# A change to a kernel

A Trainium2 kernel in Tile for eight cores. Each change is traced through the code before it is run; then its result is given, and at the end why.

## The inputs

From the reference program:

~~~python
D_MODEL = 2048
BATCH = 1
SEQ = 256
DEPTH = 1
N_HEADS_TOTAL = 16
HEAD_DIM = D_MODEL // N_HEADS_TOTAL
SWA_HEADS = 6
SWA_KV_HEADS = 2
SWA_GROUP = SWA_HEADS // SWA_KV_HEADS
WINDOW = 128
MOBA_HEADS = 4
MOBA_BLOCK = 256
MOBA_TOPK = 3
MOBA_Q_CHUNK = 64
DIFF_HEADS = 6
DIFF_QK_DIM = HEAD_DIM // 2
DIFF_V_DIM = HEAD_DIM
DIFF_Q_BLOCK = 128
MIX_WIDTH = (SWA_HEADS + MOBA_HEADS) * HEAD_DIM + DIFF_HEADS * DIFF_V_DIM
IN_SPLITS = (SWA_HEADS * HEAD_DIM, SWA_KV_HEADS * HEAD_DIM, SWA_KV_HEADS * HEAD_DIM,
             MOBA_HEADS * HEAD_DIM, MOBA_HEADS * HEAD_DIM, MOBA_HEADS * HEAD_DIM,
             DIFF_HEADS * 2 * DIFF_QK_DIM, DIFF_HEADS * 2 * DIFF_QK_DIM, DIFF_HEADS * DIFF_V_DIM)
IN_WIDTH = sum(IN_SPLITS)
IN_OFFSETS = tuple(int(o) for o in np.cumsum(IN_SPLITS)[:-1])
REL_BUCKETS = 32
REL_EXACT = REL_BUCKETS // 2
REL_MAX_DIST = 128
N_GROUPS = 4
EXPERTS_PER_GROUP = 8
N_EXPERTS = N_GROUPS * EXPERTS_PER_GROUP
TOP_E = 2
D_EXPERT = 512
def setup_float32(seed: int = 0) -> dict:
    key = jax.random.key(0)
    ks = jax.random.split(key, 24)
    def nrm(k, shape, scale):
        return jax.random.normal(k, shape, jnp.float32) * scale
    return {
        'x': nrm(ks[0], (BATCH, SEQ, D_MODEL), 1.0),
        'p': nrm(ks[1], (DEPTH, BATCH, SEQ, PLE_DIM), 1.0),
        'rel_bias': nrm(ks[2], (REL_BUCKETS, N_HEADS_TOTAL), 0.5),
        'g_final': 1.0 + nrm(ks[3], (D_MODEL,), 0.05),
        'g_mix': 1.0 + nrm(ks[4], (DEPTH, D_MODEL), 0.05),
        'w_in': nrm(ks[5], (DEPTH, D_MODEL, IN_WIDTH), D_MODEL ** -0.5),
        'swa_sinks': nrm(ks[6], (DEPTH, SWA_HEADS), 0.5),
        'lam_q1': nrm(ks[7], (DEPTH, DIFF_QK_DIM), 0.1),
        'lam_k1': nrm(ks[8], (DEPTH, DIFF_QK_DIM), 0.1),
        'lam_q2': nrm(ks[9], (DEPTH, DIFF_QK_DIM), 0.1),
        'lam_k2': nrm(ks[10], (DEPTH, DIFF_QK_DIM), 0.1),
        'diff_subln': 1.0 + nrm(ks[11], (DEPTH, DIFF_V_DIM), 0.05),
        'w_out': nrm(ks[12], (DEPTH, MIX_WIDTH, D_MODEL), MIX_WIDTH ** -0.5),
        'g_ffn': 1.0 + nrm(ks[13], (DEPTH, D_MODEL), 0.05),
        'w_group': nrm(ks[14], (DEPTH, D_MODEL, N_GROUPS), D_MODEL ** -0.5),
        'w_expert': nrm(ks[15], (DEPTH, D_MODEL, N_EXPERTS), D_MODEL ** -0.5),
        'w1': nrm(ks[16], (DEPTH, N_EXPERTS, D_MODEL, D_EXPERT), D_MODEL ** -0.5),
        'w3': nrm(ks[17], (DEPTH, N_EXPERTS, D_MODEL, D_EXPERT), D_MODEL ** -0.5),
        'w2': nrm(ks[18], (DEPTH, N_EXPERTS, D_EXPERT, D_MODEL), D_EXPERT ** -0.5),
        'g_ple': 1.0 + nrm(ks[19], (DEPTH, D_MODEL), 0.05),
        'w_ple_gate': nrm(ks[20], (DEPTH, D_MODEL, D_MODEL), D_MODEL ** -0.5),
        'w_ple_proj': nrm(ks[21], (DEPTH, PLE_DIM, D_MODEL), PLE_DIM ** -0.5),
    }
def setup_float32(seed=0):
    import zlib
    import numpy as np
    out = dict(_drawn_inputs(seed))
    spreads = {}
    factors = {'swa_sinks': 8.0, 'lam_q2': 4.545, 'lam_k2': 8.0, 'g_ple': 7.002}
    for name, (base, spread) in spreads.items():
        noise = np.random.default_rng([zlib.crc32(name.encode()), seed]).standard_normal(out[name].shape)
        drawn = base * np.exp(spread * noise) if base else spread * noise
        out[name] = __import__('jax').numpy.asarray(drawn.astype(out[name].dtype))
    for name, factor in factors.items():
        out[name] = (out[name] * factor).astype(out[name].dtype)
    return out
def setup_inputs():
    return {k: jnp.asarray(v).astype(jnp.bfloat16) for k, v in setup_float32(0).items()}
~~~

## The kernel

This version passes the check below. Parts that the changes do not touch are left out, as marked.

~~~python
from contextlib import ExitStack, contextmanager
import ml_dtypes
import numpy as np
from concourse import mybir
import concourse.bass as bass
from concourse.libnrt import PhysicalAddress, get_dma_mask_from_physical, logical_to_physical_core_id
A8 = ("core_a", "core_b", "hbm")
BF = mybir.dt.bfloat16
F32 = mybir.dt.float32
U32 = mybir.dt.uint32
AF = mybir.ActivationFunctionType
OP = mybir.AluOpType
AX = mybir.AxisListType
GROUPS = [list(range(8))]
KB = 1024
EPS = 1e-6
NEG = -1e30
C = 64
def input_shard_spec():
    return {
        "w1": (None, A8, None, None),
        "w3": (None, A8, None, None),
        "w2": (None, A8, None, None),
        "w_out": (None, None, A8),
        "w_ple_gate": (None, None, A8),
        "w_ple_proj": (None, None, A8),
        "w_group": (None, A8, None),
        "w_expert": (None, A8, None),
    }
def _bucket(n):
    n = np.maximum(n, 0)
    nf = np.maximum(n, 1).astype(np.float32)
    large = 16 + (np.log(nf / np.float32(16)) / np.float32(np.log(8.0)) * np.float32(16)).astype(np.int32)
    return np.where(n < 16, n, np.minimum(large, 31))
def _tables():
    ct = np.zeros((8, 128, 12), np.float32)
    for c in range(8):
        diff, swa = c >= 5, c < 3
        if diff:
            ct[c, :64, 0] = 64 ** -0.5
            ct[c, 64:, 1] = 64 ** -0.5
        else:
            ct[c, :, 0] = 128 ** -0.5
        ct[c, :, 2] = 1.0 if diff else 0.0
        ct[c, :, 3] = 0.0 if diff else 1.0
        ct[c, :, 4] = 0.8 if diff else 0.0
        ct[c, :, 5] = 1.0 if swa else 0.0
        ct[c, :, 6] = 0.0 if swa else NEG
        ct[c, :, 10] = c
        for t in range(2):
            ct[c, :, 8 + t] = t * 128 + np.arange(128) - 32 * c
    oh = np.zeros((2, 33, 384), np.float32)
    for kind in range(2):
        for m in range(384):
            dist = 255 - m
            ok = dist >= 0 and (kind == 0 or dist < 128)
            if ok:
                oh[kind, int(_bucket(np.array(dist))), m] = 1.0
            else:
                oh[kind, 32, m] = NEG
    cst = np.zeros((128, 448), np.float32)
    cst[:, 320:448] = np.eye(128)[::-1]
    cst[:, 0:128] = np.eye(128)
    cst[:, 128:256] = np.triu(np.ones((128, 128)), 1)
    cst[:, 256:320] = np.arange(64)[None]
    b = ml_dtypes.bfloat16
    return ct, oh.astype(b), cst.astype(b)
def kernel(tc, ins, outs):
    nc = tc.nc
    V, S, G, T = nc.vector, nc.scalar, nc.gpsimd, nc.tensor
# ... lines 71 to 77 left out
    dr = es.enter_context(tc.tile_pool(name="dr", bufs=1, space=bass.MemoryType.DRAM))
    nm = [0]
    def at(off, shape, dt, name):
        return sb.tile(shape, dt, name=name, offset=off)
    class Bump:
        def __init__(self, lo, hi):
            self.o, self.hi = lo, hi
        def __call__(self, shape, dt, name):
            n = int(np.prod(shape[1:])) * (2 if dt == BF else 4)
            o = self.o
            self.o += (n + 31) // 32 * 32
            assert self.o <= self.hi, (name, self.o, self.hi)
            return at(o, shape, dt, name)
    def bank(shape, name, dt=F32):
        return ps.tile(shape, dt, name=name, tag="b")
    keep = Bump(160 * KB, 179 * KB)
    early = Bump(179 * KB, 206 * KB)
    e3r = Bump(96 * KB, 128 * KB)
    w2r = Bump(128 * KB, 160 * KB)
    bulk_hist = []
    DEPTH = 3
    def bulk(out, in_, pace=DEPTH):
        i = nc.sync.dma_start(out=out, in_=in_)
        if len(bulk_hist) >= pace:
            tc.add_manual_dep(
                i.ins, bulk_hist[-pace].ins.name,
                mybir.DependencyInfo(mybir.DependencyClass.Sync, mybir.DependencyReason.DATA),
                reason="pace bulk loads",
            )
        if bulk_hist:
            tc.add_manual_dep(
                i.ins, bulk_hist[-1].ins.name,
                mybir.DependencyInfo(mybir.DependencyClass.NoSync, mybir.DependencyReason.DATA),
                reason="order bulk loads",
            )
        bulk_hist.append(i)
        return i
# ... lines 115 to 121 left out
    for t in range(2):
        bulk(x_sb[:, t, :], xv[:, t, :])
    pid = nc.sync.partition_id()
    pid_g = nc.gpsimd.partition_id()
    pid_v = nc.vector.partition_id()
    def ge(p, n):
        return (p + (8 - n)) // 8
    g3, g4, g5, g6, g7 = [ge(pid, n) for n in (3, 4, 5, 6, 7)]
    bnd = lambda e, hi: e.with_bounds(min_val=0, max_val=hi)
    snap = lambda e, hi: nc.sync.snap(bnd(e, hi), min_val=0, max_val=hi)
    q_off = snap(pid * 256 + g3 * 512 + g5 * 1024, 5120 - 256)
    k_off = snap(g3 * 1024 + g4 * 256 + g5 * 1536 + g6 * 256 + g7 * 256 + 768, 5120 - 256)
# ... lines 134 to 139 left out
    for k4 in range(4):
        for j, off in enumerate((q_off, k_off, v_off)):
            bulk(win[:, k4 * 4:k4 * 4 + 4, j * 256:j * 256 + 256], wv[:, k4 * 4:k4 * 4 + 4, bass.ds(off, 256)])
    wov = ins["w_out"][0].rearrange("(k p) n -> p k n", p=128)
    for k8 in range(2):
        bulk(wout[:, k8 * 8:k8 * 8 + 8, :], wov[:, k8 * 8:k8 * 8 + 8, :])
    cst = keep([128, 448], BF, "cst")
    S.dma_start(out=cst[:], in_=cst_d[:, :])
    g16 = early([16, 3, 128], BF, "g16")
    S.dma_start(out=g16[:, 0, :], in_=ins["g_mix"][0].rearrange("(k p) -> k p", p=128))
    oh = early([33, 384], BF, "oh")
    isw = nc.gpsimd.snap(bnd(1 - ge(pid_g, 3), 1), min_val=0, max_val=1)
    G.dma_start(out=oh[:], in_=oh_d[bass.ds(isw, 1)].rearrange("o p c -> p (o c)"))
    rb = keep([33, 2], BF, "rb")
    V.memset(rb[:], 1.0)
    G.dma_start(out=rb[0:32, :], in_=ins["rel_bias"][:, bass.ds(pid_g * 2, 2)])
    ct = keep([128, 12], F32, "ct")
    G.dma_start(out=ct[:], in_=ct_d[bass.ds(pid_g, 1)].rearrange("o p c -> p (o c)"))
    sinks = keep([128, 2], BF, "sinks")
    smin = nc.gpsimd.snap(bnd(pid_g * 2 - (ge(pid_g, 3) + ge(pid_g, 4) + ge(pid_g, 5) + ge(pid_g, 6) + ge(pid_g, 7)) * 2, 4), min_val=0, max_val=4)
    G.dma_start(out=sinks[:], in_=ins["swa_sinks"][0, bass.ds(smin, 2)].partition_broadcast(128))
    lamt = early([128, 4, 64], BF, "lamt")
    for i, n in enumerate(("lam_q1", "lam_k1", "lam_q2", "lam_k2")):
        G.dma_start(out=lamt[:, i, :], in_=ins[n][0].partition_broadcast(128))
    subg = keep([128, 1], BF, "subg")
    G.dma_start(out=subg[:], in_=ins["diff_subln"][0].rearrange("(p o) -> p o", o=1))
    for i, n in ((1, "g_ffn"), (2, "g_ple")):
        G.dma_start(out=g16[:, i, :], in_=ins[n][0].rearrange("(k p) -> k p", p=128))
    xsl_off = keep.o
    keep.o += 1024
    ident = cst[:, 0:128]
    tri = cst[:, 128:256]
    iotab = cst[:, 256:320]
    flip = cst[:, 320:448]
    onesb = keep([128, 128], BF, "onesb")
    V.memset(onesb[:], 1.0)
    onesf = early([128, 128], F32, "onesf")
    V.memset(onesf[:], 1.0)
    mhalf = keep([128, 4], F32, "mhalf")
    V.memset(mhalf[:], -0.5)
    warm = keep([128, 2], F32, "warm")
    S.activation(warm[:, 0:1], mhalf[:, 0:1], AF.Exp)
    identft = keep([128, 128], F32, "identf")
    V.tensor_copy(identft[:], ident)
    identf = identft[:]
    iotat = keep([128, 64], F32, "iotaf")
# ... lines 186 to 189 left out
    gmixf, gfff = gallf[:, 0, :], gallf[:, 1, :]
    def gvec(lo, hi):
        gtp = bank([128, 3, 16], "gtp0", BF)
        for i in range(lo, hi):
            T.transpose(gtp[:, i, :], g16[:, i, :], cst[0:16, 0:16])
        V.tensor_copy(gall[:, lo:hi, :], gtp[:, lo:hi, :])
        V.tensor_copy(gallf[:, lo:hi, :], gall[:, lo:hi, :])
    gvec(0, 1)
    def rsqrt(out, in_, n, name):
        V.tensor_scalar(out, in_, 1.0 / n, EPS, OP.mult, OP.add)
        G.tensor_tensor(out, out, mhalf[:, 0:out.shape[1]], OP.pow)
    for k4 in range(4):
        tp = bank([128, 4, 256], "tp", BF)
        for t in range(2):
            for kk in range(4):
                T.transpose(tp[:, kk, t * 128:t * 128 + 128], x_sb[:, t, (k4 * 4 + kk) * 128:(k4 * 4 + kk) * 128 + 128], ident)
        if k4 % 2 == 0:
            V.tensor_tensor(
                xT[:, k4 * 4:k4 * 4 + 4, :], tp[:],
                gmix[:, k4 * 4:k4 * 4 + 4].unsqueeze(2).to_broadcast([128, 4, 256]), OP.mult)
        else:
            for kk in range(4):
                S.activation(xT[:, k4 * 4 + kk, :], tp[:, kk, :], AF.Copy, scale=gmixf[:, k4 * 4 + kk:k4 * 4 + kk + 1])
    bps = bank([2, 384], "bps")
    T.matmul(bps[:], rb[:], oh[:], start=True, stop=True)
    brow = early([2, 384], BF, "brow")
    V.tensor_copy(brow[:], bps[:])
    bdram = dr.tile([2, 384], BF, name="bdram")
    G.dma_start(out=bdram[:], in_=brow[:])
    Bt = early([128, 2, 256], BF, "Bt")
    bap = bdram[:]
    G.dma_start(out=Bt[:], in_=bass.AP(tensor=bap.tensor, offset=bap.offset, ap=[[1, 128], [384, 2], [1, 256]]))
    wr = keep([128, 2, 36], BF, "wr")
    G.dma_start(out=wr[:, :, 0:4], in_=ins["w_group"][0].rearrange("(k p) n -> p k n", p=128))
    G.dma_start(out=wr[:, :, 4:36], in_=ins["w_expert"][0].rearrange("(k p) n -> p k n", p=128))
# ... lines 225 to 232 left out
    def proj(k4):
        for j, dst in ((0, qp), (1, kp)):
            for h in range(2):
                for k in range(k4 * 4, k4 * 4 + 4):
                    T.matmul(dst[:, h, :], win[:, k, j * 256 + h * 128:j * 256 + h * 128 + 128], xT[:, k, :],
                             start=(k == 0 and h == 0), stop=(k == 15), skip_group_check=True)
        for t in range(2):
            for k in range(k4 * 4, k4 * 4 + 4):
                T.matmul(vp[:, t, :], xT[:, k, t * 128:t * 128 + 128], win[:, k, 512:768],
                         start=(k == 0 and t == 0), stop=(k == 15), skip_group_check=True)
# ... lines 243 to 279 left out
    for t in range(2):
        n = 128 * (t + 1)
        for h in range(2):
# ... lines 283 to 289 left out
            P = early([128, 2, n], BF, f"P{t}{h}")
# ... lines 291 to 306 left out
    def gather(dsts):
        with tc.collective(replica_groups=GROUPS, shared_outs=dsts, sems=len(dsts)) as cc:
            def send(i, src):
                inc = cc.remote_dma_broadcast_einops(dsts[i], src, remote_sem=cc.sems[i], repeat="R p f -> S p R f")
                cc.wait_inc(cc.sems[i], inc, acquire=[dsts[i]])
            yield send
    def warmup(n, src, name):
        wt = bank([128, 256], "warm")
        for i in range(n):
            T.matmul(wt[:], ident, src, start=True, stop=True)
    hc = lambda ap: ap.rearrange("p (h c) -> p h c", h=2)
    yall = yallt
    with gather([yall[:, t] for t in range(2)]) as send:
        for t in range(2):
# ... lines 321 to 323 left out
            for h in range(2):
                P = Pt[t, h]
# ... lines 326 to 342 left out
            for h in range(2):
# ... lines 344 to 346 left out
                V.scalar_tensor_tensor(yf[:, i, :], pv[:, h, 0, :], rc[:, o:o + 1], yf[:, i, :], OP.mult, OP.add)
                S.activation(junk[:, 0:128], yf[:, i, :], AF.Square, accum_out=ssy[:, i:i + 1])
            i2 = slice(t * 2, t * 2 + 2)
            rsqrt(fy[:, i2], ssy[:, i2], 128, "fy")
            V.tensor_scalar(fy[:, i2], fy[:, i2], ct[:, 2:3], ct[:, 3:4], OP.mult, OP.add)
            V.tensor_tensor(yn[:, i2, :], yf[:, i2, :], fy[:, i2].unsqueeze(2).to_broadcast([128, 2, 128]), OP.mult)
            ytp = bank([128, 2, 128], "ytp", BF)
            for h in range(2):
                T.transpose(ytp[:, h, :], yn[:, t * 2 + h, :], ident)
            S.activation(ysend[:, t, :], ytp[:].rearrange("p a b -> p (a b)"), AF.Copy, scale=gs[:, 0:1])
            send(t, ysend[:, t, :])
# ... lines 358 to 360 left out
    hT = keep([128, 2, 256], F32, "hT")
    hall = at(179 * KB, [128, 2, 8, 166], F32, "hall")
    with gather([hall[:, t] for t in range(2)]) as send:
        for t in range(2):
            hp = bank([128, 256], "hp")
# ... lines 366 to 369 left out
            S.copy(hsend[:, t, 0:128].bitcast(BF), hs[:, t, :])
            S.activation(junk[:, 0:256], hs[:, t, :], AF.Square, accum_out=hsend[:, t, 164:165])
            htp = bank([128, 2, 128], "htp")
            for dt_ in range(2):
# ... lines 374 to 383 left out
def _moe(s):
    tc, nc, ins, outs = s["tc"], s["nc"], s["ins"], s["outs"]
    V, S, G, T = s["V"], s["S"], s["G"], s["T"]
    at, Bump, bank, bulk, gather, rsqrt = s["at"], s["Bump"], s["bank"], s["bulk"], s["gather"], s["rsqrt"]
    ident, identf, tri, onesb, junk, iota, iotab = s["ident"], s["identf"], s["tri"], s["onesb"], s["junk"], s["iotat"], s["iotab"]
    pid_v, hall, ct = s["pid_v"], s["hall"], s["ct"]
    gff, gfff, gpl, gplf = s["gff"], s["gfff"], s["gpl"], s["gallf"][:, 2, :]
    keep, mhalf = s["keep"], s["mhalf"]
    e1r = Bump(32 * KB, 64 * KB)
    e2r = Bump(64 * KB, 96 * KB)
    late = Bump(179 * KB, 206 * KB)
    w1s = [at(e * 32 * KB, [128, 16, 512], BF, f"w1_{e}") for e in range(4)]
    w3s = [at(e * 32 * KB + 16 * KB, [128, 16, 512], BF, f"w3_{e}") for e in range(4)]
    WB = (512, 512, 512, 256, 256)
    DB = (0, 512, 1024, 1536, 1792)
    NB = len(WB)
    w2c = [at(o * KB, [128, 4, 4, w], BF, f"w2_{j}") for j, (o, w) in enumerate(zip((128, 144, 0, 16, 24), WB))]
    w1v = ins["w1"][0].rearrange("e (k p) f -> e p k f", p=128)
    w3v = ins["w3"][0].rearrange("e (k p) f -> e p k f", p=128)
    w2v = ins["w2"][0].rearrange("e (k p) d -> e p k d", p=128)
    for e in range(4):
        for t, v in ((w1s[e], w1v), (w3s[e], w3v)):
            for q in range(4):
                bulk(t[:, q * 4:q * 4 + 4, :], v[e, :, q * 4:q * 4 + 4, :])
    w2m = ins["w2"][0].rearrange("e (k p) d -> p (e k) d", p=128)
    def load_w2(j):
        w = WB[j]
        n = 512 // w if j < NB - 1 else 1
        for e in range(0, 4, n):
            bulk(w2c[j][:, e:e + n, :, :].rearrange("p e k d -> p (e k) d"), w2m[:, e * 4:e * 4 + n * 4, DB[j]:DB[j] + w],
                 3 if j < NB - 1 else (3, 4, 4, 5)[e])
    new = keep
    hallb = hall[:, :, :, 0:128].bitcast(BF)
    late.o += 10624
    sm = new([128, 2, 37], F32, "sm")
    for t in range(2):
        V.tensor_reduce(sm[:, t, :], hall[:, t, :, 128:165].rearrange("p r n -> p n r"), AX.X, OP.add)
    rs = new([128, 2], F32, "rs")
    rsqrt(rs[:], sm[:, :, 36], 2048, "rs")
    u = late([128, 2, 8, 256], BF, "u")
    for t in range(2):
        S.activation(u[:, t], hallb[:, t], AF.Copy, scale=rs[:, t:t + 1])
    lg = new([128, 2, 36], F32, "lg")
    V.tensor_tensor(lg[:], sm[:, :, 0:36], rs[:].unsqueeze(2).to_broadcast([128, 2, 36]), OP.mult)
    gl = new([128, 2, 8], F32, "gl")
    V.memset(gl[:], -3e38)
# ... lines 430 to 437 left out
    goh = new([128, 2, 4], F32, "goh")
    V.tensor_tensor(goh[:], iota[:, 0:4].unsqueeze(1).to_broadcast([128, 2, 4]), gif[:].unsqueeze(2).to_broadcast([128, 2, 4]), OP.is_equal)
    gneg = new([128, 2, 4], F32, "gneg")
    V.tensor_scalar(gneg[:], goh[:], -1.0, 1e30, OP.add, OP.mult)
    em = new([128, 2, 4, 8], F32, "em")
    ev = lg[:, :, 4:36].rearrange("p t (g e) -> p t g e", g=4)
    for t in range(2):
        V.tensor_tensor(em[:, t], ev[:, t], goh[:, t, :].unsqueeze(2).to_broadcast([128, 4, 8]), OP.mult)
        V.tensor_tensor(em[:, t], em[:, t], gneg[:, t, :].unsqueeze(2).to_broadcast([128, 4, 8]), OP.add)
    et = new([128, 2, 8], F32, "et")
    ei = new([128, 2, 8], U32, "ei")
# ... lines 449 to 454 left out
    for t in range(2):
        V.tensor_tensor(oh1[:, t], iota[:, 0:32].unsqueeze(1).to_broadcast([128, 2, 32]), eif[:, t, :].unsqueeze(2).to_broadcast([128, 2, 32]), OP.is_equal)
    A = new([128, 2, 32], BF, "Amat")
    V.tensor_tensor(A[:], oh1[:, :, 0, :], oh1[:, :, 1, :], OP.add)
    spin = bank([128, 256], "spin")
    for i in range(36):
        T.matmul(spin[:], onesb[:], hallb[:, 0, i % 8, :], start=True, stop=True)
    pp = bank([128, 2, 32], "posp")
    T.matmul(pp[:, 0, :], tri, A[:, 0, :], start=True, stop=True)
    T.matmul(pp[:, 1, :], onesb[:], A[:, 0, :], start=True, stop=False)
    T.matmul(pp[:, 1, :], tri, A[:, 1, :], start=False, stop=True)
    pl = new([128, 2, 4], F32, "pl")
    lo = pid_v * 4
    V.scalar_tensor_tensor(pl[:], A[:, :, bass.ds(lo, 4)], -1000.0, pp[:, :, bass.ds(lo, 4)], OP.mult, OP.add)
    V.tensor_scalar(pl[:], pl[:], 1000.0, None, OP.add)
    D = new([128, 2, 4, C], BF, "D")
    for t in range(2):
        V.tensor_tensor(D[:, t], iota[:].unsqueeze(1).to_broadcast([128, 4, C]), pl[:, t, :].unsqueeze(2).to_broadcast([128, 4, C]), OP.is_equal)
    cnt = bank([128, 32], "cnt")
    for t in range(2):
        T.matmul(cnt[:], onesb[:], A[:, t, :], start=(t == 0), stop=(t == 1))
    most = new([128, 1], F32, "most")
    V.tensor_reduce(most[:], cnt[:, bass.ds(lo, 4)], AX.X, OP.max)
    over = new([128, 2], mybir.dt.int32, "over")
    V.tensor_scalar(over[:, 0:1], most[:], float(-C), 0.0, OP.add, OP.max)
    V.tensor_copy(over[:, 1:2], ct[:, 10:11])
    xg = late([128, 16, 4 * C], BF, "xg")
    uf = u[:].rearrange("p t r d -> p t (r d)")
    for k2 in range(8):
# ... lines 484 to 488 left out
        if k2 % 2 == 0:
            V.tensor_tensor(xg[:, k2 * 2:k2 * 2 + 2, :], xp[:], gff[:, k2 * 2:k2 * 2 + 2].unsqueeze(2).to_broadcast([128, 2, 256]), OP.mult)
        else:
            for kk in range(2):
                S.activation(xg[:, k2 * 2 + kk, :], xp[:, kk, :], AF.Copy, scale=gfff[:, k2 * 2 + kk:k2 * 2 + kk + 1])
    gd = new([128, 2, 4], F32, "gd")
    V.tensor_tensor(gd[:], lg[:, :, 0:4], gt[:, :, 0:1].to_broadcast([128, 2, 4]), OP.subtract)
    S.activation(gd[:], gd[:], AF.Exp)
    gw = new([128, 2], F32, "gw")
    V.tensor_reduce(gw[:], gd[:], AX.X, OP.add)
    V.reciprocal(gw[:], gw[:])
    e2 = new([128, 2], F32, "e2")
    V.tensor_tensor(e2[:], et[:, :, 1], et[:, :, 0], OP.subtract)
    S.activation(e2[:], e2[:], AF.Exp)
    w12 = new([128, 2, 2], F32, "w12")
    V.tensor_scalar(w12[:, :, 0], e2[:], 1.0, None, OP.add)
    V.reciprocal(w12[:, :, 0], w12[:, :, 0])
    V.tensor_tensor(w12[:, :, 0], w12[:, :, 0], gw[:], OP.mult)
    V.tensor_tensor(w12[:, :, 1], w12[:, :, 0], e2[:], OP.mult)
    gl4 = new([128, 2, 4], F32, "gl4")
    for t in range(2):
        V.tensor_scalar(gl4[:, t], oh1[:, t, 0, bass.ds(lo, 4)], w12[:, t, 0:1], None, OP.mult)
        V.scalar_tensor_tensor(gl4[:, t], oh1[:, t, 1, bass.ds(lo, 4)], w12[:, t, 1:2], gl4[:, t], OP.mult, OP.add)
    Gm = new([128, 2, 4, C], BF, "Gm")
    for t in range(2):
        V.tensor_tensor(Gm[:, t], D[:, t], gl4[:, t].unsqueeze(2).to_broadcast([128, 4, C]), OP.mult)
    wg = at(179 * KB, [128, 16, 256], BF, "wg")
    wgs = e2r([128, 16, 256], BF, "wgs")
    gfin = e2r([128, 256], BF, "gfin")
    wgv = ins["w_ple_gate"][0].rearrange("(k p) n -> p k n", p=128)
    def load_wg(lo, hi, pace=3):
        bulk(wg[:, lo:hi, :], wgv[:, lo:hi, :], pace)
    def scale_wg(lo, hi):
        for k in range(lo, hi, 4):
            V.tensor_tensor(wgs[:, k:k + 2, :], wg[:, k:k + 2, :], gpl[:, k:k + 2].unsqueeze(2).to_broadcast([128, 2, 256]), OP.mult)
            for i in range(k + 2, k + 4):
                S.activation(wgs[:, i, :], wg[:, i, :], AF.Copy, scale=gplf[:, i:i + 1])
    for j in range(2):
        load_w2(j)
    load_wg(0, 8)
    load_w2(2)
    for j in range(3, NB):
        load_w2(j)
    load_wg(8, 12, 5)
    load_wg(12, 16, 4)
    bulk(gfin[:], ins["g_final"][bass.ds(s["pid"] * 256, 256)].partition_broadcast(128), 3)
    pT = e2r([128, 2, 256], BF, "pT")
    ple_in = []
    def load_ple():
        pn = at(32 * KB, [128, 2, 256], BF, "pn")
        wpp = at(33 * KB, [128, 2, 256], BF, "wpp")
        nc.sync.dma_start(out=pn[:], in_=ins["p"][0, 0].rearrange("(t p) d -> p t d", p=128))
        nc.sync.dma_start(out=wpp[:], in_=ins["w_ple_proj"][0].rearrange("(k p) n -> p k n", p=128))
        ple_in.extend((pn, wpp))
    def ple_a():
        pn = ple_in[0]
        ptp = bank([128, 2, 256], "ptp", BF)
        for k in range(2):
            for t in range(2):
                T.transpose(ptp[:, k, t * 128:t * 128 + 128], pn[:, t, k * 128:k * 128 + 128], ident)
        V.tensor_scalar(pT[:], ptp[:], 0.5, None, OP.mult)
    def ple_b():
        prp = bank([128, 2, 256], "prp")
        hnp.append(prp)
        for t in range(2):
            for k in range(2):
                T.matmul(prp[:, t, :], pT[:, k, t * 128:t * 128 + 128], ple_in[1][:, k, :], start=(k == 0), stop=(k == 1))
# ... lines 556 to 559 left out
    for e in range(4):
# ... lines 561 to 571 left out
        if e == 0:
            GT = new([128, 2, 256], BF, "GT")
            gp = bank([128, 2, 256], "gp", BF)
            for pr in range(2):
                for t in range(2):
                    T.transpose(gp[:, pr, t * 128:t * 128 + 128], Gm[:, t, pr * 2:pr * 2 + 2, :].rearrange("p e c -> p (e c)"), ident)
            V.tensor_copy(GT[:], gp[:])
            sel = new([128, 2, 32], BF, "sel")
            for t in range(2):
                V.tensor_scalar(sel[:, t, :], iota[:, 0:32], ct[:, 8 + t:9 + t], None, OP.is_equal)
            hob = bank([128, 16, 32], "hob")
            for k in range(16):
# ... lines 584 to 588 left out
    ENG = mybir.EngineType
# ... lines 590 to 592 left out
    with tc.If(full > 0, preferred_fallthrough_block=True, label="over"):
        XC = 192
        ra = Bump(96 * KB, 128 * KB)
        rb_ = Bump(32 * KB, 44 * KB)
        wf = ra([128, 4, 2048], BF, "wf")
        xo = ra([128, 16, XC], BF, "xo")
# ... lines 599 to 605 left out
        V.memset(yx[:], 0.0)
        with tc.For_i(0, 4, 1) as e:
            for t in range(2):
                for r in range(3):
                    V.tensor_scalar(Do[:, t, r * 64:r * 64 + 64], iota[:], float(C + r * 64), pl[:, t, bass.ds(e, 1)], OP.add, OP.is_equal)
                V.tensor_scalar(Go[:, t, :], Do[:, t, :], gl4[:, t, bass.ds(e, 1)], None, OP.mult)
            gpo = bank([96, 2, 256], "gpo", BF)
            for i in range(2):
                for t in range(2):
                    T.transpose(gpo[:, i, t * 128:t * 128 + 128], Go[:, t, i * 96:i * 96 + 96], ident)
            V.tensor_copy(GTo[:], gpo[:])
            with tc.For_i(0, 16, 1) as k:
                xq = bank([128, XC], "xq")
                for t in range(2):
                    T.matmul(xq[:], uf[:, t, bass.ds(k * 128, 128)], Do[:, t, :], start=(t == 0), stop=(t == 1))
                V.tensor_scalar(xo[:, bass.ds(k, 1), :].rearrange("p o c -> p (o c)"), xq[:], gfff[:, bass.ds(k, 1)], None, OP.mult)
            with tc.For_i(0, 4, 1) as f:
                pq = [bank([128, XC], f"pq{i}") for i in range(2)]
                for i, src in enumerate((w1v, w3v)):
                    S.dma_start(out=w13[i], in_=src[bass.ds(e, 1), :, :, bass.ds(f * 128, 128)].rearrange("o p k f -> p (o k) f"))
                    for k in range(16):
# ... lines 627 to 630 left out
            S.dma_start(out=wf[:], in_=w2v[bass.ds(e, 1)].rearrange("o p k f -> p (o k) f"))
            with tc.For_i(0, 2048, 512) as d:
                for i in range(2):
                    po = bank([96, 512], "po")
                    for f in range(4):
                        T.matmul(po[:], hdo[:, f, i * 96:i * 96 + 96], wf[:, f, bass.ds(d, 512)], start=(f == 0), stop=(f == 3))
                    V.tensor_copy(oo[:, i, bass.ds(d, 512)], po[:])
            with tc.For_i(0, 16, 1) as d:
                py = bank([128, 256], "py")
                for i in range(2):
                    T.matmul(py[:], oo[:, i, bass.ds(d * 128, 128)], GTo[:, i, :], start=(i == 0), stop=(i == 1))
                yd = yx[:, bass.ds(d, 1), :].rearrange("p o c -> p (o c)")
                V.tensor_tensor(yd, yd, py[:], OP.add)
    ND = [w // 128 for w in WB]
    og = [e1r([128, 2, 512], BF, f"og{i}") for i in range(2)]
    yT = [e1r([128, 8, n, 32], BF, f"yT{i}") for i, n in enumerate(ND)]
    rec = [e1r([128, 8, n * 32], BF, f"rec{i}") for i, n in enumerate(ND)]
    fall = e2r([128, 2, 8, 256], BF, "fall")
    G.memset(fall[:], 0.0)
    fs = e2r([128, 2, 256], BF, "fs")
    hb2 = [e1r([128, n * 32], BF, f"hb2_{i}") for i, n in enumerate(ND)]
    H2 = e1r([128, 8, 8, 64], BF, "H2")
    GR = [slice(d // 256, (d + w) // 256) for d, w in zip(DB, WB)]
    late2 = Bump(188 * KB, 206 * KB)
    sqs = [late2([128, w // 256, 8, 64], BF, f"sqs{i}") for i, w in enumerate(WB)]
    s2p = bank([128, 2], "s2p")
    gtp = [bank([128, 256], f"gtp{t}") for t in range(2)]
    def down(j):
        w = WB[j]
        o = og[j % 2]
        for pr in range(2):
            op_ = bank([128, w], "op_")
            for i in range(2):
                e = pr * 2 + i
                for f in range(4):
                    T.matmul(op_[i * 64:i * 64 + 64, :], hd[:, f, e, :], w2c[j][:, e, f, :], start=(f == 0), stop=(f == 3), skip_group_check=True)
            (S.copy if pr else V.tensor_copy)(o[:, pr, 0:w], op_[:])
        for d2 in range(ND[j] // 2):
            yp = [bank([128, 2, 128], f"yp{i}") for i in range(2)]
            for pr in range(2):
                for i in range(2):
                    for dd in range(2):
                        d = d2 * 2 + dd
                        T.matmul(yp[i][:, dd, :], o[:, pr, d * 128:d * 128 + 128], GT[:, pr, i * 128:i * 128 + 128],
                                 start=(pr == 0 and dd == 0), stop=(pr == 1), skip_group_check=True)
            for i in range(2):
                (S.copy if i else V.tensor_copy)(
                    yT[j][:, i * 4:i * 4 + 4, d2 * 2:d2 * 2 + 2, :].rearrange("p s d t -> p d s t"),
                    yp[i][:].rearrange("p d (s t) -> p d s t", s=4))
    def total(j):
        n = ND[j]
        k0 = DB[j] // 128
        sp = bank([128, n * 32], "sump")
        T.matmul(sp[:], ident, ho[:, k0:k0 + n, :].rearrange("p k t -> p (k t)"), start=True, stop=False)
        for r in range(8):
            T.matmul(sp[:], ident, rec[j][:, r, :], start=False, stop=(r == 7))
        for g in range(n // 2):
            V.tensor_copy(hb2[j][:, g * 64:g * 64 + 64].rearrange("p (t k) -> p k t", k=2), sp[:, g * 64:g * 64 + 64].rearrange("p (k t) -> p k t", k=2))
    cols = lambda ap, t, half: ap[:, t * 4:t * 4 + 4, half:64:2].rearrange("p r t -> p (r t)")
    def squares(j):
        n, gr = ND[j], GR[j]
        sq = sqs[j][:, 0:n // 2]
        for i in range(2):
            r = slice(i * 4, i * 4 + 4)
            if i or j == 3:
                V.tensor_tensor(sq[:, :, r, :], H2[:, gr, r, :], H2[:, gr, r, :], OP.mult)
            else:
                S.activation(sq[:, :, r, :], H2[:, gr, r, :], AF.Square)
    def stats(j, t):
        sq = sqs[j]
        for dd in range(ND[j]):
            k = DB[j] // 128 + dd
            T.matmul(s2p[:, t:t + 1], cols(sq[:, dd // 2], t, k % 2), onesb[:, 0:1],
                     start=(k == 0 and t == 0), stop=(k == 15), skip_group_check=True)
    def gate_mm(j, t):
        for dd in range(ND[j]):
            k = DB[j] // 128 + dd
            T.matmul(gtp[t][:], cols(H2[:, k // 2], t, k % 2), wgs[:, k, :],
                     start=(k == 0), stop=(k == 15), skip_group_check=True)
    def gate(j):
        squares(j)
        for t in range(2):
            gate_mm(j, t)
    h2o = e2r([128, 2, 256], BF, "h2o")
    h3 = e2r([128, 2, 256], F32, "h3")
    rs2 = new([128, 2], F32, "rs2")
    own = new([128, 2], F32, "own")
    ssl = new([128, 2, 2], F32, "ssl")
    V.memset(ssl[:], 0.0)
    ssa = new([128, 2, 8, 2], F32, "ssa")
    V.memset(ssa[:], 0.0)
    hnp = [None, None]
    def last_gate(j):
        squares(j)
        V.tensor_copy(h2o[:], H2[:, bass.ds(pid_v, 1), :, :].rearrange("p o r (t k) -> p (o k) (r t)", k=2))
        for t in range(2):
            stats(j, t)
        V.tensor_scalar(rs2[:], s2p[:], 4.0 / 2048, 4 * EPS, OP.mult, OP.add)
        for t in range(2):
            G.tensor_tensor(rs2[:, t:t + 1], rs2[:, t:t + 1], mhalf[:, 0:1], OP.pow)
        for t in range(2):
            gate_mm(j, t)
        ple_b()
        for t in range(2):
            hnp[t] = bank([128, 256], f"hnp{t}", BF)
            for k in range(2):
                T.transpose(hnp[t][:, k * 128:k * 128 + 128], h2o[:, k, t * 128:t * 128 + 128], ident)
        for t in range(2):
            S.activation(h3[:, t], gtp[t][:], AF.Tanh, scale=rs2[:, t:t + 1])
        def gated(t):
            V.scalar_tensor_tensor(h3[:, t], h3[:, t], 1.0, hnp[2][:, t], OP.add, OP.mult)
        def plus(t):
            V.tensor_tensor(h3[:, t], h3[:, t], hnp[t][:], OP.add)
            S.activation(junk[:, 0:256], h3[:, t], AF.Square, accum_out=ssl[:, t, 0:1])
        def gain(t):
            V.tensor_tensor(fs[:, t, :], h3[:, t], gfin[:], OP.mult)
        for t in range(2):
            if t == 0:
                gated(0)
                plus(0)
                gated(1)
            else:
                plus(1)
            gain(t)
            collect(t)
        for t in range(2):
            V.tensor_scalar(own[:, t:t + 1], ssl[:, t, 0:1], 1.0 / 2048, EPS, OP.mult, OP.add)
    with tc.collective(replica_groups=GROUPS, shared_outs=[r[:] for r in rec] + [H2[:, g] for g in range(8)] + [fall[:, t] for t in range(2)] + [ssa[:, t] for t in range(2)], sems=NB + 12) as cc:
        def a2a(j):
            with tc.If(full_g > 0):
                for d in range(ND[j]):
                    yd = yT[j][:, :, d, :]
                    G.tensor_tensor(yd, yd, yx[:, DB[j] // 128 + d, :].rearrange("p (s t) -> p s t", s=8), OP.add)
            inc = cc.remote_dma_broadcast_einops(rec[j][:], yT[j][:].rearrange("p s d t -> p s (d t)"), remote_sem=cc.sems[j], rearrange="R P S F -> S P R F")
            cc.wait_inc(cc.sems[j], inc, acquire=[rec[j][:]])
        def gat(j):
            for g in range(GR[j].start, GR[j].stop):
                i = g - GR[j].start
                inc = cc.remote_dma_broadcast_einops(H2[:, g], hb2[j][:, i * 64:i * 64 + 64], remote_sem=cc.sems[NB + g], repeat="R p x -> S p R x")
                cc.wait_inc(cc.sems[NB + g], inc, acquire=[H2[:, g]])
        def collect(t):
            for arm in tc.SwitchCoreId([mybir.EngineType.Pool]):
                rank = arm.logical % 8
                first = arm.logical - rank
                phys = [logical_to_physical_core_id(first + r, arm.node_id_4 & 1, trn_type="TRN2") for r in range(8)]
                assert phys[rank] == arm.pa.phys
                to = PhysicalAddress.from_phys(phys[0])
                masks = [get_dma_mask_from_physical(p, phys[0]) for p in phys]
                for dst, src in ((ssa, ssl), (fall, fs)):
                    sem = cc.sems[NB + (8 if dst is fall else 10) + t]
                    if rank:
                        cc.remote_dma(dst[:, t, rank, :], src[:, t, :], remote_sem=sem, pid=to.pnc, routing_id=to.rid, dma_engine_mask=masks[rank])
                    else:
                        cc.wait_inc(sem, sum(bin(m).count("1") for m in masks[1:]), acquire=[dst[:, t]])
        down(0), a2a(0)
        down(1), a2a(1), total(0), gat(0)
        scale_wg(0, 8)
        down(2), a2a(2), total(1), gat(1)
        down(3), a2a(3)
        gate(0)
        stats(0, 0), stats(0, 1)
        down(4), a2a(4)
        load_ple()
        total(2), gat(2)
        gate(1)
        scale_wg(8, 12)
        total(3), gat(3)
        stats(1, 0), stats(1, 1)
        total(4), gat(4)
        scale_wg(12, 16)
        ple_a()
        gate(2)
        gate(3)
        stats(2, 0), stats(2, 1)
        stats(3, 0), stats(3, 1)
        last_gate(4)
    ssf = new([128, 2], F32, "ssf")
    rsf = new([128, 2], F32, "rsf")
    r3 = Bump(96 * KB, 128 * KB)
    ob = r3([128, 2, 2048], BF, "ob")
    def rstd(t):
        V.tensor_reduce(ssf[:, t:t + 1], ssa[:, t, 1:8, 0:1].rearrange("p r o -> p o r"), AX.X, OP.add)
        V.scalar_tensor_tensor(ssf[:, t:t + 1], ssf[:, t:t + 1], 1.0 / 2048, own[:, t:t + 1], OP.mult, OP.add)
        G.tensor_tensor(rsf[:, t:t + 1], ssf[:, t:t + 1], mhalf[:, 0:1], OP.pow)
    def store(t, lo, hi):
        a = max(lo, 1)
        if lo == 0:
            if t == 0:
                V.tensor_scalar(ob[:, t, 0:256], fs[:, t, :], rsf[:, t:t + 1], None, OP.mult)
            else:
                S.activation(ob[:, t, 0:256], fs[:, t, :], AF.Copy, scale=rsf[:, t:t + 1])
        if hi > a:
            V.tensor_scalar(ob[:, t, a * 256:hi * 256].rearrange("p (r d) -> p r d", d=256), fall[:, t, a:hi, :], rsf[:, t:t + 1], None, OP.mult)
        nc.sync.dma_start(out=outs[0][0, t * 128:t * 128 + 128, lo * 256:hi * 256], in_=ob[:, t, lo * 256:hi * 256])
    with tc.If(core == 0):
        rstd(0), store(0, 0, 1), store(0, 1, 4), rstd(1), store(0, 4, 8), store(1, 0, 4), store(1, 4, 8)
    order.close()
~~~

## The check

Each version is built for the chip and then run in the instruction-level simulator with its race detector on. The run must end, and the outputs must be finite and agree with the reference within bounds. A version can fail by a data race, a semaphore race, a deadlock, NaN or inf, wrong values, a read of memory that it has not written, or a refusal by the build. The simulator fills memory that was never written with NaN and refuses most reads of bytes that still belong to an earlier tile. Tile gives a tile its slot at its first write; tiles of one tag take their slots in the order in which the code first writes them, while other ready work may be reordered; a deadlock over slots is found when the kernel is built.

## Change 1, to the kernel above

~~~diff
--- before.py
+++ after.py
@@ -33,7 +33,7 @@
     large = 16 + (np.log(nf / np.float32(16)) / np.float32(np.log(8.0)) * np.float32(16)).astype(np.int32)
     return np.where(n < 16, n, np.minimum(large, 31))
 def _tables():
-    ct = np.zeros((8, 128, 12), np.float32)
+    ct = np.zeros((8, 128, 16), np.float32)
     for c in range(8):
         diff, swa = c >= 5, c < 3
         if diff:
@@ -47,6 +47,7 @@
         ct[c, :, 5] = 1.0 if swa else 0.0
         ct[c, :, 6] = 0.0 if swa else NEG
         ct[c, :, 10] = c
+        ct[c, np.arange(128), 12 + np.arange(128) // 32] = 1.0
         for t in range(2):
             ct[c, :, 8 + t] = t * 128 + np.arange(128) - 32 * c
     oh = np.zeros((2, 33, 384), np.float32)
@@ -153,7 +154,7 @@
     rb = keep([33, 2], BF, "rb")
     V.memset(rb[:], 1.0)
     G.dma_start(out=rb[0:32, :], in_=ins["rel_bias"][:, bass.ds(pid_g * 2, 2)])
-    ct = keep([128, 12], F32, "ct")
+    ct = keep([128, 16], F32, "ct")
     G.dma_start(out=ct[:], in_=ct_d[bass.ds(pid_g, 1)].rearrange("o p c -> p (o c)"))
     sinks = keep([128, 2], BF, "sinks")
     smin = nc.gpsimd.snap(bnd(pid_g * 2 - (ge(pid_g, 3) + ge(pid_g, 4) + ge(pid_g, 5) + ge(pid_g, 6) + ge(pid_g, 7)) * 2, 4), min_val=0, max_val=4)
@@ -408,10 +409,9 @@
     w2m = ins["w2"][0].rearrange("e (k p) d -> p (e k) d", p=128)
     def load_w2(j):
         w = WB[j]
-        n = 512 // w if j < NB - 1 else 1
+        n = 512 // w
         for e in range(0, 4, n):
-            bulk(w2c[j][:, e:e + n, :, :].rearrange("p e k d -> p (e k) d"), w2m[:, e * 4:e * 4 + n * 4, DB[j]:DB[j] + w],
-                 3 if j < NB - 1 else (3, 4, 4, 5)[e])
+            bulk(w2c[j][:, e:e + n, :, :].rearrange("p e k d -> p (e k) d"), w2m[:, e * 4:e * 4 + n * 4, DB[j]:DB[j] + w])
     new = keep
     hallb = hall[:, :, :, 0:128].bitcast(BF)
     late.o += 10624
@@ -516,8 +516,8 @@
     wgs = e2r([128, 16, 256], BF, "wgs")
     gfin = e2r([128, 256], BF, "gfin")
     wgv = ins["w_ple_gate"][0].rearrange("(k p) n -> p k n", p=128)
-    def load_wg(lo, hi, pace=3):
-        bulk(wg[:, lo:hi, :], wgv[:, lo:hi, :], pace)
+    def load_wg(lo, hi):
+        bulk(wg[:, lo:hi, :], wgv[:, lo:hi, :])
     def scale_wg(lo, hi):
         for k in range(lo, hi, 4):
             V.tensor_tensor(wgs[:, k:k + 2, :], wg[:, k:k + 2, :], gpl[:, k:k + 2].unsqueeze(2).to_broadcast([128, 2, 256]), OP.mult)
@@ -529,8 +529,8 @@
     load_w2(2)
     for j in range(3, NB):
         load_w2(j)
-    load_wg(8, 12, 5)
-    load_wg(12, 16, 4)
+    load_wg(8, 12)
+    load_wg(12, 16)
     bulk(gfin[:], ins["g_final"][bass.ds(s["pid"] * 256, 256)].partition_broadcast(128), 3)
     pT = e2r([128, 2, 256], BF, "pT")
     ple_in = []
@@ -651,9 +651,12 @@
     hb2 = [e1r([128, n * 32], BF, f"hb2_{i}") for i, n in enumerate(ND)]
     H2 = e1r([128, 8, 8, 64], BF, "H2")
     GR = [slice(d // 256, (d + w) // 256) for d, w in zip(DB, WB)]
-    late2 = Bump(188 * KB, 206 * KB)
-    sqs = [late2([128, w // 256, 8, 64], BF, f"sqs{i}") for i, w in enumerate(WB)]
-    s2p = bank([128, 2], "s2p")
+    late2 = Bump(188 * KB, 197 * KB)
+    sqo = [late2([128, n * 32], BF, f"sqo{i}") for i, n in enumerate(ND)]
+    s2p = bank([128, 1], "s2p")
+    rsl = new([128, 2], F32, "rsl")
+    V.memset(rsl[:], 0.0)
+    rsa = new([128, 8, 2], F32, "rsa")
     gtp = [bank([128, 256], f"gtp{t}") for t in range(2)]
     def down(j):
         w = WB[j]
@@ -687,33 +690,28 @@
         for g in range(n // 2):
             V.tensor_copy(hb2[j][:, g * 64:g * 64 + 64].rearrange("p (t k) -> p k t", k=2), sp[:, g * 64:g * 64 + 64].rearrange("p (k t) -> p k t", k=2))
     cols = lambda ap, t, half: ap[:, t * 4:t * 4 + 4, half:64:2].rearrange("p r t -> p (r t)")
-    def squares(j):
-        n, gr = ND[j], GR[j]
-        sq = sqs[j][:, 0:n // 2]
-        for i in range(2):
-            r = slice(i * 4, i * 4 + 4)
-            if i or j == 3:
-                V.tensor_tensor(sq[:, :, r, :], H2[:, gr, r, :], H2[:, gr, r, :], OP.mult)
-            else:
-                S.activation(sq[:, :, r, :], H2[:, gr, r, :], AF.Square)
-    def stats(j, t):
-        sq = sqs[j]
+    def stats(j):
+        V.tensor_tensor(sqo[j][:], hb2[j][:], hb2[j][:], OP.mult)
         for dd in range(ND[j]):
             k = DB[j] // 128 + dd
-            T.matmul(s2p[:, t:t + 1], cols(sq[:, dd // 2], t, k % 2), onesb[:, 0:1],
-                     start=(k == 0 and t == 0), stop=(k == 15), skip_group_check=True)
+            c = dd // 2 * 64 + dd % 2
+            T.matmul(s2p[:], sqo[j][:, c:c + 63:2].unsqueeze(1).to_broadcast([128, 4, 32]), onesb[:, 0:1],
+                     start=(k == 0), stop=(k == 15), skip_group_check=True)
+    def send_stats():
+        V.tensor_scalar(rsl[:, 0:1], s2p[:], 4.0 / 2048, 4 * EPS, OP.mult, OP.add)
+        G.tensor_tensor(rsl[:, 0:1], rsl[:, 0:1], mhalf[:, 0:1], OP.pow)
     def gate_mm(j, t):
         for dd in range(ND[j]):
             k = DB[j] // 128 + dd
             T.matmul(gtp[t][:], cols(H2[:, k // 2], t, k % 2), wgs[:, k, :],
                      start=(k == 0), stop=(k == 15), skip_group_check=True)
     def gate(j):
-        squares(j)
         for t in range(2):
             gate_mm(j, t)
     h2o = e2r([128, 2, 256], BF, "h2o")
     h3 = e2r([128, 2, 256], F32, "h3")
     rs2 = new([128, 2], F32, "rs2")
+    pick = new([128, 4], F32, "pick")
     own = new([128, 2], F32, "own")
     ssl = new([128, 2, 2], F32, "ssl")
     V.memset(ssl[:], 0.0)
@@ -721,15 +719,11 @@
     V.memset(ssa[:], 0.0)
     hnp = [None, None]
     def last_gate(j):
-        squares(j)
         V.tensor_copy(h2o[:], H2[:, bass.ds(pid_v, 1), :, :].rearrange("p o r (t k) -> p (o k) (r t)", k=2))
         for t in range(2):
-            stats(j, t)
-        V.tensor_scalar(rs2[:], s2p[:], 4.0 / 2048, 4 * EPS, OP.mult, OP.add)
-        for t in range(2):
-            G.tensor_tensor(rs2[:, t:t + 1], rs2[:, t:t + 1], mhalf[:, 0:1], OP.pow)
-        for t in range(2):
             gate_mm(j, t)
+        for t in range(2):
+            V.scalar_tensor_tensor(pick[:], rsa[:, t * 4:t * 4 + 4, 0], 1.0, ct[:, 12:16], OP.mult, OP.mult, accum_out=rs2[:, t:t + 1])
         ple_b()
         for t in range(2):
             hnp[t] = bank([128, 256], f"hnp{t}", BF)
@@ -755,7 +749,7 @@
             collect(t)
         for t in range(2):
             V.tensor_scalar(own[:, t:t + 1], ssl[:, t, 0:1], 1.0 / 2048, EPS, OP.mult, OP.add)
-    with tc.collective(replica_groups=GROUPS, shared_outs=[r[:] for r in rec] + [H2[:, g] for g in range(8)] + [fall[:, t] for t in range(2)] + [ssa[:, t] for t in range(2)], sems=NB + 12) as cc:
+    with tc.collective(replica_groups=GROUPS, shared_outs=[r[:] for r in rec] + [H2[:, g] for g in range(8)] + [fall[:, t] for t in range(2)] + [ssa[:, t] for t in range(2)] + [rsa[:]], sems=NB + 13) as cc:
         def a2a(j):
             with tc.If(full_g > 0):
                 for d in range(ND[j]):
@@ -788,21 +782,22 @@
         down(2), a2a(2), total(1), gat(1)
         down(3), a2a(3)
         gate(0)
-        stats(0, 0), stats(0, 1)
+        stats(0)
         down(4), a2a(4)
         load_ple()
         total(2), gat(2)
         gate(1)
         scale_wg(8, 12)
         total(3), gat(3)
-        stats(1, 0), stats(1, 1)
+        stats(1), stats(2)
         total(4), gat(4)
+        stats(3), stats(4), send_stats()
+        inc = cc.remote_dma_broadcast_einops(rsa[:], rsl[:], remote_sem=cc.sems[NB + 12], repeat="R p x -> S p R x")
+        cc.wait_inc(cc.sems[NB + 12], inc, acquire=[rsa[:]])
         scale_wg(12, 16)
         ple_a()
         gate(2)
         gate(3)
-        stats(2, 0), stats(2, 1)
-        stats(3, 0), stats(3, 1)
         last_gate(4)
     ssf = new([128, 2], F32, "ssf")
     rsf = new([128, 2], F32, "rsf")
~~~

### Trace

1. The hunks, in order.
- `_tables`: `ct` grows from 12 to 16 columns. Columns 12 to 15 receive a one-hot over `p // 32`.
- `keep`: the tile `ct` becomes `[128, 16]` F32.
- `load_w2`: chunk 4 now loads in two DMAs instead of four, and the custom paces go.
- `load_wg` and its calls: every pace becomes 3.
- `sqs` goes. `sqo` (five BF tiles from 188 KB) arrives, with `s2p` narrowed to `[128, 1]` and new `rsl` and `rsa` in `keep`.
- `squares` and the old `stats` go. The new `stats(j)` works on `hb2[j]`, and `send_stats` is new.
- `gate` and `last_gate` lose their statistics. `rs2` now comes from `rsa` through `pick` and `ct[:, 12:16]`.
- The collective gains the shared output `rsa[:]` and semaphore `NB + 12`.
- The schedule moves `stats` and adds a broadcast after `gat(4)`.

2. The table. `ct[c, np.arange(128), 12 + np.arange(128) // 32] = 1.0` puts partition 0 at column 12, partition 70 at column 14 and partition 127 at column 15. All are below 16. The tile and its DMA have 16 columns in `ct_d[bass.ds(pid_g, 1)]`. The declaration of `ct_d` is left out. The old row was 48 bytes, which `Bump` rounds to 64; the new row is 64, so no later `keep` tile moves.

3. The loads. For `j=4`, `w=256` and `n=2`, so `e` takes 0 and 2. The source slices are `w2m[:, 0:8, 1792:2048]` and `w2m[:, 8:16, 1792:2048]`. The destinations are two experts by four k each, also 8 rows of 256. Can pace 3 close a cycle? A load waits for `bulk_hist[-3]`, which is already issued ahead of it, and the NoSync edge follows issue order. Both edges point backwards in the same list. Buffers and the order of tiles written are unchanged, so no load waits on a later one.

4. Space. The `sqo` rows are 256, 256, 256, 128 and 128 bytes, 1024 in all from 188 KB = 192512 to 193536. `wg` ends at 187 KB. `hall` occupies 183296 to 193920, so `sqo` lies over its tail. The reads of `hall` printed are `sm` and `u`, at the head of `_moe`, and `sqo[0]` is first written after `total(0)`. Tile tracks releases of the tile, so that write waits. `u` begins at 193920 and is not touched. `keep` grows by 32 + 64 + 32 = 128 bytes; its total cannot be formed from the printed lines.

5. Does `hb2[j]` hold full values? `total(j)` sums `ho` and eight `rec[j]` rows into `sp`, then V writes `hb2[j]` for all `g`. It holds this core's 32 tokens with features on partitions. Within each 64 columns the index is `t*2 + k`. Every `stats(j)` follows its `total(j)`: `stats(0)` after `total(0)`, `stats(1), stats(2)` after `total(2)` and `total(3)`, `stats(3), stats(4)` after `total(4)`. Each `hb2[j]` is its own tile, also read by `gat(j)`. These two reads of an SBUF tile do not conflict.

6. The columns in `stats`. For `dd=0`, `c=0` and the slice `0:63:2` gives 32 elements ending at 62. For `dd=1`, `c=1` and it ends at 63. For `dd=3`, `c=65` and `65:128:2` ends at 127, inside the 128 columns. For `j=4`, width 64, `dd=1` ends at 63. The k of a slice is `dd % 2` and `g` is `dd // 2`, matching the layout.

7. Is the stationary operand legal? `sqo[j][:, c:c + 63:2].unsqueeze(1).to_broadcast([128, 4, 32])` is BF in SBUF with 128 partitions and free dims [0, 4], [2, 32], 128 columns in all. It repeats along the free dim only, and dim 0 steps one row, as the Trainium skill's SBUF page requires. That page describes operands as a start address with step/count pairs, so a zero step is expressible. The old `cols` collapsed to a single dim; this one does not. The moving operand is `onesb[:, 0:1]`, so the output is `[128, 1]`, matching `s2p`. The Trainium skill does not say how fast weight load treats a repeated block, and its condition speaks of column step, not correctness. A refusal by an unseen builder check remains possible but no printed line shows one.

8. Accumulation. k runs 0–3, 4–7, 8–11, 12–13, 14–15 over the five calls. `start` is true at k=0 only and `stop` at k=15. The PSUM page says `first_mm` clears the bank's bits over the written quadrants; all four are written by the first matmul, one column. The group sits alone in its bank, since live tiles do not share one, so `gtp` groups with their own starts cannot clear it. V reads only after k=15, in `send_stats`.

9. Bank slots. `s2p` is still first written after `gate(0)`, as the old `stats(0, 0)` was. Its last read moves earlier, from `last_gate` to `send_stats`. In code order the bank's last read therefore comes before the first writes of `ptp`, `prp` and the two `hnp` tiles. Demand falls; no new tile carries tag `b`.

10. Partition layout and the normaliser. Output partition q holds the sum for local token `q % 32`, repeated four times. V computes `rsl[:, 0:1]` as `4.0 / 2048 * s + 4 * EPS`. G raises it to −0.5 with `mhalf[:, 0:1]`. G touches SBUF only; the PSUM operand is V's single one. Column 1 of `rsl` was zeroed by the memset, so the eight bytes sent per partition are all written.

11. The broadcast. Source `[128, 2]`, destination `[128, 8, 2]`, with `"R p x -> S p R x"` as for `H2[:, g]`, which is also not preset and is filled by the same call. Every rank sends, so all eight slots arrive, one's own included as with `H2`. Indices in use: 0–4 for `a2a`, `NB+0..7` for `gat`, `NB+8, 9` for `fall`, `NB+10, 11` for `ssa`, then `NB+12`, the last of `NB + 13`. One wait uses it, with the `inc` of its own call. Can different increments meet it? Only that call names it.

12. Is there a cycle? The send needs G's pow, which needs `s2p`, which needs `hb2[4]`, which needs `rec[4]`. Peers send `rec[4]` from `down(4)`, before any of their `rsa` waits. No peer needs `rsa` to produce an earlier send. `rsa` is read only in `last_gate`, before `collect`.

13. The read in `last_gate`. For row tile t and partition q, the owner is core `t*4 + q // 32`. `rsa[:, t * 4:t * 4 + 4, 0]` gives four candidates and `ct[:, 12:16]` selects `q // 32`. For t=1, q=70: slot 6, local token 6, global row 198 = 32*6 + 6. Correct. All operands start in quadrant 0, so the two-SBUF-input hazard does not arise. `accum_out=rs2[:, t:t + 1]` must sum four products, three of them zero; the Trainium skill does not state the reduction for this instruction. If it sums, `rs2` equals the old value. `pick` is rewritten for t=1 on the same engine, under Tile's dependencies. S reads `rs2` as Tanh scale afterwards.

14. Values and removed blocks. The old squares were BF squares of the gathered `H2`, whose bytes are copies of `hb2`; the new ones square the same BF values. The removed writers `squares` leave no reader of `sqs`. No remaining line reads `s2p` with two columns.

15. Weighing. No fault appears in the traced indices, semaphores, banks or slots. The riskiest new access is the read of `rsa`, and `cc.wait_inc(cc.sems[NB + 12], inc, acquire=[rsa[:]])` closes it. Residual risk is the two-dim repeated stationary operand (a build refusal) and the accumulator's reduction (wrong values). The forecast is a pass.

Verdict before the run: it passes the check (chance of passing: 80 in 100).

### Result

The version was refused by the build.

~~~text
AssertionError: matmul: the stationary operand (lhsT) lowers to [[128, 128], [0, 4], [2, 32]], which must be a [K, M] pattern with exactly one free dimension (got 3 dims including the partition dim); slice or rearrange lhsT so its free dims merge (the compiler back end: "RHS AP can only have one free dimension")
~~~

## Trying a fix

The message concerns the matmul in `stats`. Its `lhsT`, `sqo[j][:, c:c + 63:2].unsqueeze(1).to_broadcast([128, 4, 32])`, lowers to `[[128, 128], [0, 4], [2, 32]]`: the partitions, four repeats at step 0, and 32 tokens at step 2. The two free dims do not merge, because a repeat would need step 64 rather than 0. Exactly one is allowed. Change 1 brought this operand in; the `cols` slices merge to one dim. A repair can supply the same 128 columns at one step. The repeat can move to the vector engine: its squares then fill `[n, 4, 32]`, so `sqo[j][:, dd]` is 128 contiguous columns. This keeps sixteen matmuls and all four quadrants of `s2p`. Four matmuls of 32 columns per k would also serve, but need sixty-four and open groups per quadrant.

~~~diff
--- before.py
+++ after.py
@@ -653,5 +653,5 @@
     GR = [slice(d // 256, (d + w) // 256) for d, w in zip(DB, WB)]
     late2 = Bump(188 * KB, 197 * KB)
-    sqo = [late2([128, n * 32], BF, f"sqo{i}") for i, n in enumerate(ND)]
+    sqo = [late2([128, n, 4, 32], BF, f"sqo{i}") for i, n in enumerate(ND)]
     s2p = bank([128, 1], "s2p")
     rsl = new([128, 2], F32, "rsl")
@@ -692,9 +692,10 @@
     cols = lambda ap, t, half: ap[:, t * 4:t * 4 + 4, half:64:2].rearrange("p r t -> p (r t)")
     def stats(j):
-        V.tensor_tensor(sqo[j][:], hb2[j][:], hb2[j][:], OP.mult)
         for dd in range(ND[j]):
             k = DB[j] // 128 + dd
             c = dd // 2 * 64 + dd % 2
-            T.matmul(s2p[:], sqo[j][:, c:c + 63:2].unsqueeze(1).to_broadcast([128, 4, 32]), onesb[:, 0:1],
+            hv = hb2[j][:, c:c + 63:2].unsqueeze(1).to_broadcast([128, 4, 32])
+            V.tensor_tensor(sqo[j][:, dd], hv, hv, OP.mult)
+            T.matmul(s2p[:], sqo[j][:, dd].rearrange("p r t -> p (r t)"), onesb[:, 0:1],
                      start=(k == 0), stop=(k == 15), skip_group_check=True)
     def send_stats():
~~~

Steps 32 and 1 over `[4, 32]` merge into one free dim of 128, which the builder asks for. The vector inputs keep two free dims, as `D` has with its broadcasts. The five tiles take 16 * 256 = 4096 bytes from 188 KB, ending at 192 KB, inside `late2`; they now reach into `u`, whose readers come earlier in program order. What the refusal may have hidden is the `accum_out` of `scalar_tensor_tensor` and the small `rsa` broadcast. Passing is likely. Chance of passing: 80 in 100.

The patched version passed the check.

The run confirms that the build accepts the one-dimension operand and that the outputs agree with the reference; it was not run on a chip. It also supports `accum_out` summing and the `rsa` broadcast. The patch cures the fault for the check and keeps all of the change. It gives up five squaring instructions for sixteen, and the `sqo` tiles take 4096 bytes instead of 1024, so they also wait for the reads of `u`.

## Why change 1 failed

The deciding rule comes from the message: the stationary operand of a matmul is a [K, M] pattern whose free dimensions must merge into one. Before the change each `cols` slice kept it, because its row step of 64 equals 32 tokens times their step of 2.

On a chip. The build refuses this version, so no program exists and nothing reaches a chip.

The trace in hindsight. Step 7 went wrong. It wrote out the right pattern, "free dims [0, 4], [2, 32]", argued that a zero step is expressible in an access pattern, and observed that "The old `cols` collapsed to a single dim; this one does not", but drew no rule from that and left a refusal by an unseen builder check as a mere possibility. That a general operand can carry several step/count pairs was taken to cover the stationary operand of a matmul. In the printed matmuls with visible lhsT layouts, stationary operands such as `ident`, `onesb[:]` and the `win` slices have one free dimension. That pattern pointed to the rule, though the rule itself is stated only by the message. Step 15 listed this as residual risk but gave it too little weight.

Step 4 also went wrong in a detail that did not decide the result: it named `sm` and `u` as the printed reads of `hall`, but the 36 `spin` matmuls read it too, through `hallb[:, 0, i % 8, :]`.

Step 13 left open whether `accum_out` sums; the patched version keeps that instruction and passed, which supports the sum.

To carry over. When a change builds a matmul's stationary operand from any view with more than one free dim, such as a broadcast or a slice of a larger tile, write its step/count pairs and check that the free dims merge into one (outer step equal to inner step times inner count); a zero-step repeat with a count above one, ahead of a dim of more than one element with a nonzero step, does not merge.
